# A change to a kernel

A Trainium2 kernel in Tile for eight cores. Each change is traced through the code before it is run; then its result is given, and at the end why.

## The inputs

From the reference program:

~~~python
D_MODEL = 1024
BATCH = 1
SEQ = 1024
DEPTH = 1
N_MEM = 256
EPS = 1e-6
NEG_INF = -1e30
D_FF = 2816
N_HEADS_A = 8
D_QK = 64
D_V = 64
Q_LORA = 256
KV_LORA = 256
N_IDX = 4
D_IDX = 64
TOPK_MAX = 256
Q_BLOCK = 128
CONV_CH = 512
CONV_WIDTH = 31
N_HEADS_M = 4
D_HEAD_M = 128
N_BRANCH = 3
SPLITS = (Q_LORA, KV_LORA, D_IDX, N_IDX, 2 * CONV_CH, N_HEADS_M * D_HEAD_M, N_BRANCH * D_MODEL)
D_IN = sum(SPLITS)
kernel_name = "hybrid_dsa_conformer_memory_block"
_drawn_inputs = setup_float32
def setup_float32(seed: int = 0) -> dict:
    key = jax.random.key(0)
    ks = iter(jax.random.split(key, 40))
    def dense(shape, fan_in):
        return jax.random.normal(next(ks), (DEPTH,) + shape, jnp.float32) * (fan_in ** -0.5)
    def gain(n):
        return 1.0 + 0.02 * jax.random.normal(next(ks), (DEPTH, n), jnp.float32)
    def bias(n):
        return 0.02 * jax.random.normal(next(ks), (DEPTH, n), jnp.float32)
    x = jax.random.normal(next(ks), (BATCH, SEQ, D_MODEL), jnp.float32)
    mem = jax.random.normal(next(ks), (BATCH, N_MEM, D_MODEL), jnp.float32)
    return {
        "x": x, "mem": mem,
        "ffn1_pre_g": gain(D_MODEL), "ffn1_post_g": gain(D_MODEL),
        "ffn1_w_gu": dense((D_MODEL, 2 * D_FF), D_MODEL), "ffn1_w_down": dense((D_FF, D_MODEL), D_FF),
        "mix_pre_g": gain(D_MODEL), "mix_post_g": gain(D_MODEL),
        "w_in": dense((D_MODEL, D_IN), D_MODEL),
        "q_norm_g": gain(Q_LORA), "kv_norm_g": gain(KV_LORA),
        "w_uq": dense((Q_LORA, N_HEADS_A * D_QK), Q_LORA),
        "w_uk": dense((KV_LORA, N_HEADS_A, D_QK), KV_LORA),
        "w_uv": dense((KV_LORA, N_HEADS_A, D_V), KV_LORA),
        "w_idx_q": dense((Q_LORA, N_IDX * D_IDX), Q_LORA),
        "idx_ln_g": gain(D_IDX), "idx_ln_b": bias(D_IDX),
        "w_dsa_o": dense((N_HEADS_A * D_V, D_MODEL), N_HEADS_A * D_V),
        "w_dw": dense((CONV_WIDTH, CONV_CH), CONV_WIDTH), "b_dw": bias(CONV_CH),
        "conv_ln_g": gain(CONV_CH), "conv_ln_b": bias(CONV_CH),
        "w_conv_out": dense((CONV_CH, D_MODEL), CONV_CH),
        "mem_norm_g": gain(D_MODEL),
        "w_mem_kv": dense((D_MODEL, 2 * N_HEADS_M * D_HEAD_M), D_MODEL),
        "w_mem_o": dense((N_HEADS_M * D_HEAD_M, D_MODEL), N_HEADS_M * D_HEAD_M),
        "w_out": dense((D_MODEL, D_MODEL), D_MODEL),
        "ffn2_pre_g": gain(D_MODEL), "ffn2_post_g": gain(D_MODEL),
        "ffn2_w_gu": dense((D_MODEL, 2 * D_FF), D_MODEL), "ffn2_w_down": dense((D_FF, D_MODEL), D_FF),
    }
def setup_float32(seed=0):
    import zlib
    import numpy as np
    out = dict(_drawn_inputs(seed))
    spreads = {}
    factors = {'ffn1_pre_g': 2.982,
     'ffn1_post_g': 4.151,
     'mix_post_g': 11.235,
     'q_norm_g': 4.911,
     'kv_norm_g': 8.0,
     'idx_ln_g': 5.5,
     'idx_ln_b': 5.389,
     'conv_ln_g': 29.592,
     'conv_ln_b': 34.56,
     'mem_norm_g': 8.0,
     'ffn2_pre_g': 23.153,
     'ffn2_post_g': 33.824,
     'b_dw': 5.812}
    for name, (base, spread) in spreads.items():
        noise = np.random.default_rng([zlib.crc32(name.encode()), seed]).standard_normal(out[name].shape)
        drawn = base * np.exp(spread * noise) if base else spread * noise
        out[name] = __import__('jax').numpy.asarray(drawn.astype(out[name].dtype))
    for name, factor in factors.items():
        out[name] = (out[name] * factor).astype(out[name].dtype)
    return out
def setup_inputs():
    return {k: jnp.asarray(v).astype(jnp.bfloat16) for k, v in setup_float32(0).items()}
~~~

## The kernel

This version passes the check below.

~~~python
from contextlib import ExitStack
import concourse.bass as bass
import concourse.tile as tile
from concourse import mybir
from concourse.masks import make_identity
from concourse.libnrt import PhysicalAddress, get_dma_mask_from_physical, logical_to_physical_core_id
from concourse.kernels.custom_comms.operand import DstId, remote_transfer
F32 = mybir.dt.float32
BF = mybir.dt.bfloat16
FH = mybir.dt.float16
I16 = mybir.dt.int16
U16 = mybir.dt.uint16
ACT = mybir.ActivationFunctionType
ALU = mybir.AluOpType
AX = mybir.AxisListType
GROUPS = [list(range(8))]
W_SLOTS = 9
EPS = 1e-6
BIG = float(2.0 ** 100)
TOPK = 256
def routes(arm, ranks, per):
    base = arm.logical - arm.logical % 8
    phys = {r: logical_to_physical_core_id(base + r, arm.node_id_4, trn_type="TRN2") for r in ranks}
    mask = {r: get_dma_mask_from_physical(arm.pa.phys, phys[r]) for r in ranks}
    taken, found = 0, []
    for r in sorted(ranks, key=lambda r: bin(mask[r]).count("1")):
        free = [e for e in range(16) if (mask[r] & ~taken) >> e & 1][:per]
        assert len(free) == per
        m = sum(1 << e for e in free)
        taken |= m
        found.append((r, phys[r], m))
    return found
def input_shard_spec():
    return {"w_mem_kv": (None, None, ("core_a", "core_b", "hbm"))}
def kernel(tc, ins, outs):
    nc = tc.nc
    out = outs[0]
    pid = nc.partition_id()
    with ExitStack() as ctx:
        P = lambda name, bufs=1, **kw: ctx.enter_context(tc.tile_pool(name=name, bufs=bufs, **kw))
        const = P("const")
        wpool = P("w", bufs=W_SLOTS)
        work = P("work")
        ps2 = P("ps2", bufs=1, space=bass.MemoryType.PSUM)
        convp = P("convp")
        ctx.enter_context(tc.manual_schedule())
        body(tc, nc, ins, out, pid, const, wpool, work, ps2, convp)
def body(tc, nc, ins, out, pid, const, wpool, work, ps2, convp):
    mm = nc.tensor.matmul
    def psA():
        return ps2.tile([128, 512], F32, name="psA", tag="A", bufs=2)
    def psB():
        return ps2.tile([128, 1024], F32, name="psB", tag="B", bufs=2)
    def psC(dt=F32, n=512):
        return ps2.tile([128, n], dt, name="psC", tag="C", bufs=2)
    def wk(shape, dt, name, tag=None, bufs=1):
        return work.tile(shape, dt, name=name, tag=tag or name, bufs=bufs)
    def sends_to(cc, arm, targets, per, sem, src, dst):
        out_ = []
        for r, phys, engines in routes(arm, targets, per):
            pa = PhysicalAddress.from_phys(phys)
            out_.append(remote_transfer(dst_ids=[DstId(rid=pa.rid, pnc=pa.pnc)], dma_engine_mask=engines,
                                        remote_sem=sem.sem, src=src, dst=dst))
        return out_
    def send(i, arr, src):
        for arm in tc.SwitchCoreId([mybir.EngineType.Pool]):
            T["cc"].remote_dma_fused(sends_to(T["cc"], arm, range(8), 2, T["cc"].sems[i], src, arr[:, arm.logical % 8, :]))
    def send_shift(i, arr, src):
        n = src.shape[-1]
        for arm in tc.SwitchCoreId([mybir.EngineType.Pool]):
            me, todo = arm.logical % 8, []
            for r, phys, engines in routes(arm, range(8), 2):
                pa = PhysicalAddress.from_phys(phys)
                off = 1 if r < me else 0
                todo.append(remote_transfer(dst_ids=[DstId(rid=pa.rid, pnc=pa.pnc)], dma_engine_mask=engines,
                                            remote_sem=T["cc"].sems[i].sem, src=src, dst=arr[:, (r - me) % 8, off:off + n]))
            T["cc"].remote_dma_fused(todo)
    def send_bc(i, arr, src):
        T["cc"].remote_dma_broadcast_einops(arr, src, remote_sem=T["cc"].sems[i], repeat="R p f -> S p R f")
    def arrive(i, arr):
        T["cc"].wait_inc(T["cc"].sems[i], 16, acquire=[arr])
    xb = wk([128, 1024], BF, "xb", "t1")
    nc.sync.dma_start(out=xb[:], in_=ins["x"][0].rearrange("(p r) d -> r p d", r=8)[bass.ds(pid, 1)].squeeze(0))
    def row_load(name, eng):
        t = wk([128, 1024], BF, "r_" + name, "grow", 4)
        eng.dma_start(out=t[:], in_=ins[name][0].partition_broadcast(128))
        return t
    g_f1 = row_load("ffn1_pre_g", nc.scalar)
    mhalf = const.tile([128, 1], F32, name="mhalf")
    nc.vector.memset(mhalf[:], -0.5)
    warm = const.tile([128, 1], F32, name="warm")
    nc.scalar.activation(warm[:], mhalf[:], ACT.Square)
    ident = const.tile([128, 128], BF, name="ident")
    make_identity(nc, ident[:])
    idh = const.tile([128, 128], FH, name="idh")
    nc.vector.tensor_copy(idh[:], ident[:])
    ones = const.tile([1, 128], BF, name="ones")
    nc.vector.memset(ones[:], 1.0)
    memb = wk([128, 2, 1024], BF, "memb", "z1")
    def keep_warm(n):
        z = psC()
        for i in range(n):
            mm(z[:], lhsT=ident[:], rhs=ident[:].unsqueeze(1).to_broadcast([128, 4, 128]), start=True, stop=True)
    keep_warm(14)
    def wtile():
        t = wpool.tile([128, 2048], BF, name="wt", tag="wt")
        return t[:]
    def w_cols(src, c0, n, t=None):
        t = wtile() if t is None else t
        v = t[:, :8 * n].rearrange("p (k n) -> p k n", k=8)
        nc.sync.dma_start(out=v, in_=src[:, c0:c0 + n].rearrange("(k p) n -> p k n", p=128))
        return v
    def w_rows(src, k0, t=None):
        t = wtile() if t is None else t
        v = t.rearrange("p (k n) -> p k n", k=2)
        nc.sync.dma_start(out=v, in_=src[k0 * 128:(k0 + 2) * 128, :].rearrange("(k p) n -> p k n", p=128))
        return v
    HALF = [slice(0, 512), slice(512, 1024)]
    def rpow(ss, add, more=None):
        m = wk([128, 1], F32, "rm", "rsm", 4)
        if more is None:
            nc.vector.tensor_scalar(m[:], ss, add, None, ALU.add)
        else:
            nc.vector.scalar_tensor_tensor(m[:], ss, add, more, ALU.add, ALU.add)
        r = wk([128, 1], F32, "rr", "rsr", 8)
        nc.gpsimd.tensor_tensor(r[:], m[:], mhalf[:], ALU.pow)
        return r
    def sumsq(src, n):
        junk = wk([128, 1024], BF, "sqj", "sqa")
        ss = wk([128, 1], F32, "ss", "ss", 8)
        nc.scalar.activation(junk[:, :n], src, ACT.Square, accum_out=ss[:])
        return ss
    def transpose8(src, dst, engs):
        for i, e in enumerate(engs):
            tp = psC(FH, 1024)
            tv = tp[:, 0:512].rearrange("p (k n) -> p k n", k=4)
            for k in range(4):
                nc.tensor.transpose(tv[:, k, :], src[:, (4 * i + k) * 128:(4 * i + k + 1) * 128], idh[:])
            if e == "v":
                nc.vector.tensor_copy(dst[:, 4 * i:4 * i + 4, :], tv)
            else:
                nc.scalar.copy(dst[:, 4 * i:4 * i + 4, :], tv)
    def pre_norm(x, g, name, two):
        ss = [wk([128, 1], F32, "ss", "ss", 8) for n in range(2)]
        junk = wk([128, 1024], BF, "sqj", "sqa")
        xg = wk([128, 1024], F32, "xg", "big")
        for n in range(2):
            nc.scalar.activation(junk[:, HALF[n]], x[:, HALF[n]], ACT.Square, accum_out=ss[n][:])
        for n in range(2):
            nc.vector.scalar_tensor_tensor(xg[:, HALF[n]], x[:, HALF[n]], 32.0, g[:, HALF[n]], ALU.mult, ALU.mult)
            if n == 0:
                r = rpow(ss[0][:], 1024.0 * EPS, ss[1][:])
        hi = wk([128, 1024], FH, "hi", "xn")
        nc.vector.tensor_scalar(hi[:, HALF[0]], xg[:, HALF[0]], r[:], None, ALU.mult)
        nc.scalar.activation(hi[:, HALF[1]], xg[:, HALF[1]], ACT.Copy, scale=r[:])
        hT = wk([128, 8, 128], FH, name, "hT")
        transpose8(hi, hT, "va")
        if not two:
            return [hT], None
        lo = wk([128, 1024], FH, "lo", "xl")
        lT = wk([128, 8, 128], FH, name + "l", "lT")
        for n in range(2):
            nc.vector.scalar_tensor_tensor(lo[:, HALF[n]], xg[:, HALF[n]], r[:], hi[:, HALF[n]], ALU.mult, ALU.subtract)
        return [hT, lT], lambda: transpose8(lo, lT, "va")
    def ffn(hts, low, w_gu, w_down, places={}, hooks={}):
        acc = [psA() for n in range(2)]
        pend = []
        def down(i, hh, wd):
            order = [(s, n) for n in range(2) for s in range(2)] if i == 10 else [(s, n) for s in range(2) for n in range(2)]
            for s, n in order:
                mm(acc[n][:], lhsT=hh[:, s, :], rhs=wd[:, s, HALF[n]], start=(i == 0 and s == 0), stop=(i == 10 and s == 1))
        for i in range(11):
            wg = w_cols(w_gu, i * 256, 256, places.get(3 * i))
            wu = w_cols(w_gu, 2816 + i * 256, 256, places.get(3 * i + 1))
            wd = w_rows(w_down, 2 * i, places.get(3 * i + 2))
            gu = ps2.tile([128, 4, 128], F32, name="gu", tag="B", bufs=2)
            nh = len(hts)
            order = [(s, a) for s in range(4) for a in range(nh)]
            for s, a in order:
                if i == 0 and nh == 2 and (s, a) == (0, 1):
                    low()
                w = (wg, wg, wu, wu)[s]
                nk = 6 if a else 8
                for k in range(nk):
                    mm(gu[:, s, :], lhsT=w[:, k, (s % 2) * 128:(s % 2 + 1) * 128], rhs=hts[a][:, k, :],
                       start=(k == 0 and a == 0), stop=(k == nk - 1 and a == nh - 1))
            th = wk([128, 2, 128], F32, "th", "th", 2)
            nc.scalar.activation(th[:], gu[:, 0:2, :], ACT.Tanh, scale=0.5)
            ga = wk([128, 2, 128], F32, "ga", "ga", 2)
            nc.vector.scalar_tensor_tensor(ga[:], th[:], 1.0, gu[:, 0:2, :], ALU.add, ALU.mult)
            hh = wk([128, 2, 128], FH, "hh", "hh", 3)
            nc.vector.tensor_tensor(hh[:], ga[:], gu[:, 2:4, :], ALU.mult)
            pend.append((i, hh, wd))
            if i >= 1:
                down(*pend.pop(0))
            for f in hooks.get(i, ()):
                f()
        down(*pend.pop(0))
        return acc
    def post_norm(acc, x, gp, ysc, osc, out_t):
        ss = [wk([128, 1], F32, "ss", "ss", 8) for n in range(2)]
        junk = wk([128, 1024], BF, "sqj", "sqa")
        t = wk([128, 1024], F32, "pt", "pt")
        for n in range(2):
            nc.scalar.activation(junk[:, HALF[n]], acc[n][:], ACT.Square, accum_out=ss[n][:])
        for n in range(2):
            nc.vector.scalar_tensor_tensor(t[:, HALF[n]], acc[n][:], 32.0 * osc, gp[:, HALF[n]], ALU.mult, ALU.mult)
            if n == 0:
                r = rpow(ss[0][:], 1024.0 * EPS * ysc * ysc, ss[1][:])
        for o, sl in out_t:
            nc.vector.scalar_tensor_tensor(o, t[:, sl], r[:], x[:, sl], ALU.mult, ALU.add)
    def halves(t):
        return [(t[:, HALF[n]], HALF[n]) for n in range(2)]
    hts, low = pre_norm(xb, g_f1, "hT1", True)
    T = {}
    gathers = ExitStack()
    def loads_r():
        T["rows"] = wk([1, 3, 1024], BF, "rows", "gt")
        for i, name in enumerate(("mem_norm_g", "ffn1_post_g", "mix_pre_g")):
            nc.sync.dma_start(out=T["rows"][:, i, :], in_=ins[name][:])
    def row_bcast(i, key):
        T[key] = wk([128, 1024], BF, key, "grow", 4)
        for n in range(2):
            z = psC()
            mm(z[:], lhsT=ones[:], rhs=T["rows"][:, i, HALF[n]], start=True, stop=True)
            nc.scalar.copy(T[key][:, HALF[n]], z[:])
    def loads_m():
        nc.sync.dma_start(out=memb[:], in_=ins["mem"][0].rearrange("(t p) d -> p t d", p=128))
    def loads_a():
        T["wmk"] = wk([128, 8, 128], BF, "wmk", "pm")
        nc.sync.dma_start(out=T["wmk"][:], in_=ins["w_mem_kv"][0].rearrange("(k p) n -> p k n", p=128))
        T["wdw"] = wk([32, 512], BF, "wdw_n")
        nc.sync.dma_start(out=T["wdw"][:31, :], in_=ins["w_dw"][0])
        T["b_dw"] = const.tile([1, 512], BF, name="b_dw")
        nc.sync.dma_start(out=T["b_dw"][:], in_=ins["b_dw"][:])
    def loads_b():
        T["sm_g"] = const.tile([128, 640], BF, name="sm_g")
        for name, c0, n in (("q_norm_g", 0, 256), ("kv_norm_g", 256, 256), ("idx_ln_g", 512, 64), ("idx_ln_b", 576, 64)):
            nc.sync.dma_start(out=T["sm_g"][:, c0:c0 + n], in_=ins[name][0].partition_broadcast(128))
    def loads_c():
        T["wiq"] = const.tile([128, 2, 4, 2, 64], BF, name="wiq")
        for hh in range(2):
            for k in range(2):
                nc.sync.dma_start(out=T["wiq"][:, k, :, hh, :], in_=ins["w_idx_q"][0][k * 128:(k + 1) * 128].rearrange("p (h d) -> p h d", h=4))
        T["wuq"] = const.tile([128, 2, 512], BF, name="wuq")
        nc.sync.dma_start(out=T["wuq"][:], in_=ins["w_uq"][0].rearrange("(k p) n -> p k n", p=128))
    def loads_d():
        T["wuk_n"] = wk([128, 2, 512], BF, "wuk_n", "pmT")
        nc.sync.dma_start(out=T["wuk_n"][:], in_=ins["w_uk"][0].rearrange("(k p) h d -> p k (h d)", p=128))
    def loads_e():
        for hh in range(2):
            for k in range(2):
                nc.sync.dma_start(
                    out=T["wuv"][:, k].rearrange("p (t two) n -> p t two n", two=2)[:, :, hh, hh * 64:(hh + 1) * 64],
                    in_=ins["w_uv"][0].rearrange("(k p) (t two) d -> p k t two d", p=128, two=2)[:, k, :, hh])
    def mem_norm(t):
        if t == 0:
            T["memT"] = wk([128, 8, 256], FH, "memT", "z2")
        ss = sumsq(memb[:, t, :], 1024)
        r = rpow(ss[:], 1024.0 * EPS)
        m1 = wk([128, 1024], F32, "m1", "rl")
        nc.vector.scalar_tensor_tensor(m1[:], memb[:, t, :], 32.0, T["g_mem"][:], ALU.mult, ALU.mult)
        mn = wk([128, 1024], FH, "mn", ("mn", "sqj")[t])
        nc.vector.tensor_scalar(mn[:], m1[:], r[:], None, ALU.mult)
        T["mn%d" % t] = mn
    def mem_t(t):
        transpose8(T["mn%d" % t], T["memT"][:, :, t * 128:(t + 1) * 128], "aa")
    def mem_kv():
        mkp = psC()
        for k in range(8):
            mm(mkp[:, :256], lhsT=T["wmk"][:, k, :], rhs=T["memT"][:, k, :], start=(k == 0), stop=(k == 7))
        T["mk_mine"] = wk([128, 256], FH, "mk_mine")
        nc.scalar.copy(T["mk_mine"][:], mkp[:, :256])
        mk_all, k_all = wk([128, 8, 256], FH, "mk_all"), wk([128, 8, 128], FH, "k_all")
        kv_all, u_all = wk([128, 8, 256], FH, "kv_all"), wk([128, 8, 532], FH, "u_all", "u")
        T["mk_all"], T["k_all"], T["kv_all"], T["u_all"] = mk_all, k_all, kv_all, u_all
        T["cc"] = gathers.enter_context(tc.collective(replica_groups=GROUPS, shared_outs=[mk_all[:], k_all[:], kv_all[:], u_all[:]],
                                                      sems=4, stream="in"))
        send_bc(0, mk_all[:], T["mk_mine"][:])
        arrive(0, mk_all[:])
    def mem_v():
        T["vmp"] = ps2.tile([128, 2, 4, 128], FH, name="vmp", tag="B", bufs=2)
        for m in range(2):
            for h in range(4):
                nc.tensor.transpose(T["vmp"][:, m, h, :], T["mk_all"][:, 4 + h, m * 128:(m + 1) * 128], idh[:])
    def conv_taps():
        wshp = psC()
        for ct in range(4):
            mm(wshp[:, ct * 31:(ct + 1) * 31], lhsT=T["wdw"][:31, ct * 128:(ct + 1) * 128], rhs=ident[:31, :31], start=True, stop=True)
        T["wsh"] = const.tile([128, 4, 31], F32, name="wsh")
        nc.vector.tensor_scalar(T["wsh"][:], wshp[:, :124].rearrange("p (c m) -> p c m", c=4), 0.5, None, ALU.mult)
    def conv_diag(i0, i1):
        if i0 == 0:
            T["diag"] = convp.tile([128, 4, 31, 128], BF, name="diag", tag="diag")
        for i in range(i0, i1):
            ct, m = divmod(i, 31)
            if i % 4 == 3:
                nc.scalar.activation(T["diag"][:, ct, m, :], ident[:], ACT.Copy, scale=T["wsh"][:, ct, m:m + 1])
            else:
                nc.vector.tensor_scalar(T["diag"][:, ct, m, :], ident[:], T["wsh"][:, ct, m:m + 1], None, ALU.mult)
    def uk_transposed():
        ukp = psC(BF, 1024)[:].rearrange("p (t c) -> p t c", t=4)
        for t in range(4):
            for k in range(2):
                nc.tensor.transpose(ukp[:, t, k * 128:(k + 1) * 128], T["wuk_n"][:, k, t * 128:(t + 1) * 128], ident[:])
        wukT = const.tile([128, 4, 256], BF, name="wukT")
        nc.scalar.copy(wukT[:], ukp)
        return wukT
    def masks_pool():
        T["big"] = wk([128, 1032], F32, "big", "big")
        nc.gpsimd.iota(T["big"][:], pattern=[[1, 1032]], base=0, channel_multiplier=-8, allow_small_or_imprecise_dtypes=True)
        T["bcnt"] = const.tile([128, 16, 3], F32, name="bcnt")
        nc.gpsimd.memset(T["bcnt"][:], 1e9)
        T["bval"] = const.tile([128, 16, 3], F32, name="bval")
        nc.gpsimd.memset(T["bval"][:], 0.0)
        for b in range(16):
            nc.gpsimd.memset(T["bval"][:, b, 0:1], float(2 ** b))
            nc.gpsimd.memset(T["bval"][:, b, 2:3], -float(2 ** (b - 1)) if b else -1.0)
        T["u_mine"] = wk([128, 4, 132], FH, "u_mine")
        nc.gpsimd.memset(T["u_mine"][:], 0.0)
        T["qh"] = wk([128, 8, 128], FH, "qh")
        nc.gpsimd.memset(T["qh"][:], 0.0)
        T["wuv"] = const.tile([128, 2, 8, 128], BF, name="wuv")
        nc.gpsimd.memset(T["wuv"][:], 0.0)
    def masks():
        big = T["big"]
        nc01 = wk([128, 1024], BF, "nc01", "mn")
        nc.vector.tensor_scalar(nc01[:], big[:, bass.ds(7 - pid, 1024)], 7.0, None, ALU.is_gt)
        T["kcap"] = wk([128, 1024], I16, "kcap")
        nc.vector.tensor_scalar(T["kcap"][:], nc01[:], -65535.0, 32767.0, ALU.mult, ALU.add)
        T["selm"] = const.tile([128, 8, 8, 16], BF, name="selm")
        nc.vector.tensor_scalar(T["selm"][:], ident[:].rearrange("p (j q) -> p j q", j=8).unsqueeze(2).to_broadcast([128, 8, 8, 16]),
                                -BIG, None, ALU.mult)
    hooks = {
        0: [masks_pool, loads_r],
        2: [loads_m, masks, lambda: row_bcast(0, "g_mem")],
        3: [lambda: row_bcast(1, "gp1")],
        4: [loads_a, lambda: mem_norm(0)],
        5: [lambda: mem_norm(1), conv_taps],
        6: [lambda: mem_t(0), loads_b],
        7: [lambda: mem_t(1)],
        8: [mem_kv],
        9: [loads_d],
    }
    for i in range(5, 10):
        hooks.setdefault(i, []).append(lambda a=(i - 5) * 25: conv_diag(a, min(a + 25, 124)))
    acc = ffn(hts, low, ins["ffn1_w_gu"][0], ins["ffn1_w_down"][0], hooks=hooks)
    w_in = ins["w_in"][0]
    w2 = w_cols(w_in, 512, 68)
    w0 = w_cols(w_in, 0, 256)
    wq = [w_cols(w_in, 1604, 256)]
    w1 = w_cols(w_in, 256, 256)
    wq.append(w_cols(w_in, 1860, 256))
    loads_c()
    wu = [w_cols(w_in, 580 + i * 256, 256) for i in range(2)]
    wu += [w_cols(w_in, 1092 + i * 256, 256) for i in range(2)]
    x1 = wk([128, 1024], F32, "x1")
    mem_v()
    post_norm(acc, xb, T["gp1"], 2.0, 0.5, halves(x1))
    row_bcast(2, "g_mix")
    wukT = uk_transposed()
    keep_warm(10)
    u_mine = T["u_mine"]
    sm_g, wiq, wuq, wuv = T["sm_g"], T["wiq"], T["wuq"], T["wuv"]
    selm, bcnt, bval, kcap, qh, diag = T["selm"], T["bcnt"], T["bval"], T["kcap"], T["qh"], T["diag"]
    mk_all, k_all, kv_all, u_all = T["mk_all"], T["k_all"], T["kv_all"], T["u_all"]
    hts, low = pre_norm(x1, T["g_mix"], "hT2", True)
    hT, lT = hts
    zk = psC()
    zb = [psA() for n in range(2)]
    z_k, z_ckv, z_cq = zk[:, 0:64], zb[0][:, 0:256], zb[1][:, 0:256]
    def proj(dst, h, w, start, stop):
        for k in range(8):
            mm(dst, lhsT=h[:, k, :], rhs=w[:, k, :], start=(start and k == 0), stop=(stop and k == 7))
    def proj_t(dst, w, c):
        for k in range(8):
            mm(dst, lhsT=w[:, k, c * 128:(c + 1) * 128], rhs=hT[:, k, :], start=(k == 0), stop=(k == 7))
    vm = wk([128, 2, 4, 128], FH, "vm")
    nc.scalar.copy(vm[:], T["vmp"][:])
    proj(zk[:, :68], hT, w2, True, False)
    low()
    proj(z_cq, hT, w0, True, False)
    proj(zk[:, :68], lT, w2, False, True)
    proj(z_cq, lT, w0, False, True)
    def gate_weights(i):
        return [w_cols(w_in, 2116 + i * 512 + c * 256, 256) for c in range(2)]
    mark = wk([1, 2, 16], FH, "mark")
    marks = []
    def hold(src):
        nc.sync.dma_start(out=mark[:, len(marks), :], in_=src[0:1, 0:16])
        marks.append(src)
    st6 = wk([128, 6], F32, "st6")
    mv = wk([128, 2], F32, "mv")
    nc.vector.bn_stats(st6[:], z_k)
    nc.vector.bn_aggr(mv[:], st6[:])
    kr = rpow(mv[:, 1:2], EPS)
    widx = wk([128, 4], F32, "widx")
    nc.vector.tensor_copy(widx[:], zk[:, 64:68])
    kn = wk([128, 64], F32, "kn")
    nc.vector.scalar_tensor_tensor(kn[:], z_k, mv[:, 0:1], sm_g[:, 512:576], ALU.subtract, ALU.mult)
    kk = wk([128, 2, 64], FH, "kk")
    for half in range(2):
        nc.vector.scalar_tensor_tensor(kk[:, half, :], kn[:], kr[:], sm_g[:, 576:640], ALU.mult, ALU.add)
    ss_q = sumsq(z_cq, 256)
    rq = rpow(ss_q[:], 256.0 * EPS)
    cq1 = wk([128, 256], F32, "cq1", "cq1", 2)
    nc.vector.scalar_tensor_tensor(cq1[:], z_cq, 16.0, sm_g[:, 0:256], ALU.mult, ALU.mult)
    cqn = wk([128, 2, 256], FH, "cqn")
    nc.vector.tensor_scalar(cqn[:, 0, :], cq1[:], rq[:], None, ALU.mult)
    nc.vector.scalar_tensor_tensor(cqn[:, 1, :], cq1[:], rq[:], cqn[:, 0, :], ALU.mult, ALU.subtract)
    zm = psC()
    zmv = zm[:].rearrange("p (i n) -> p i n", i=4)
    for i in range(2):
        proj_t(zmv[:, i, :], wq[0], i)
    tp = psC(FH, 1024)
    nc.tensor.transpose(tp[:, 0:128], kk[:].rearrange("p a b -> p (a b)"), idh[:])
    kT = wk([128, 128], FH, "kT")
    nc.scalar.copy(kT[:], tp[:, 0:128])
    send(1, k_all[:], kT[:])
    G = {4: gate_weights(4)}
    proj(z_ckv, hT, w1, True, True)
    ss_kv = sumsq(z_ckv, 256)
    rkv = rpow(ss_kv[:], 256.0 * EPS)
    tp = psC(FH, 1024)
    for i in range(4):
        nc.tensor.transpose(tp[:, i * 128:(i + 1) * 128], cqn[:, i // 2, (i % 2) * 128:(i % 2 + 1) * 128], idh[:])
    cqT = wk([128, 4, 128], FH, "cqT")
    nc.vector.tensor_copy(cqT[:], tp[:, 0:512].rearrange("p (i n) -> p i n", i=4))
    hold(cqT[:].rearrange("p i n -> p (i n)"))
    G[5] = gate_weights(5)
    ckv1 = wk([128, 256], F32, "ckv1", "cq1", 2)
    nc.vector.scalar_tensor_tensor(ckv1[:], z_ckv, 16.0, sm_g[:, 256:512], ALU.mult, ALU.mult)
    ckvn = wk([128, 256], FH, "ckvn")
    nc.vector.tensor_scalar(ckvn[:], ckv1[:], rkv[:], None, ALU.mult)
    for i in range(2, 4):
        proj_t(zmv[:, i, :], wq[1], i - 2)
    qmT = wk([128, 4, 128], FH, "qmT")
    nc.scalar.copy(qmT[:], zmv)
    zi = psC()
    ziv = zi[:].rearrange("p (h n) -> p h n", h=4)
    for h in range(4):
        for i in range(4):
            mm(ziv[:, h, :], lhsT=wiq[:, i % 2, h].rearrange("p a b -> p (a b)"), rhs=cqT[:, i, :], start=(i == 0), stop=(i == 3))
    tp = psC(FH, 1024)
    for i in range(2):
        nc.tensor.transpose(tp[:, i * 128:(i + 1) * 128], ckvn[:, i * 128:(i + 1) * 128], idh[:])
    qix = wk([128, 4, 128], FH, "qix")
    nc.scalar.copy(qix[:], ziv)
    nc.vector.tensor_tensor(qix[64:128], ziv[64:128], qix[64:128], ALU.subtract)
    snd = wk([128, 256], FH, "snd")
    nc.scalar.copy(snd[:], tp[:, 0:256])
    send_bc(2, kv_all[:], snd[:])
    arrive(1, k_all[:])
    hold(snd)
    ml = psB()
    for h in range(4):
        mm(ml[:, h * 256:(h + 1) * 256], lhsT=qmT[:, h, :], rhs=mk_all[:, h, :], start=True, stop=True)
    mls = wk([128, 4, 256], F32, "mls", "pt")
    nc.scalar.copy(mls[:], ml[:].rearrange("p (h m) -> p h m", h=4))
    zq = psC()
    zqv = zq[:].rearrange("p (i n) -> p i n", i=4)
    for i in range(4):
        for k in range(2):
            mm(zqv[:, i, :], lhsT=wuq[:, k, i * 128:(i + 1) * 128], rhs=cqT[:, k, :], start=(k == 0), stop=(k == 1))
    zu = [psA() for n in range(2)]
    zuv = [z[:].rearrange("p (i n) -> p i n", i=4) for z in zu]
    qhv = qh[:].rearrange("p (i two) n -> p i two n", two=2)
    nc.scalar.copy(qhv[0:64, :, 0, :], zqv[0:64])
    nc.scalar.copy(qhv[64:128, :, 1, :], zqv[64:128])
    sacc = wk([128, 1024], F32, "sacc", "big")
    def score(h):
        zs = psB()
        for n in range(2):
            mm(zs[:, HALF[n]], lhsT=qix[:, h, :], rhs=k_all[:, n * 4:(n + 1) * 4, :], start=True, stop=True)
        if h == 0:
            nc.vector.tensor_scalar(sacc[:], zs[:], 0.0, widx[:, 0:1], ALU.max, ALU.mult)
        else:
            rl = wk([128, 1024], F32, "rl", ("z2", "rl")[h % 2])
            nc.scalar.activation(rl[:], zs[:], ACT.Relu)
            nc.vector.scalar_tensor_tensor(sacc[:], rl[:], widx[:, h:h + 1], sacc[:], ALU.mult, ALU.add)
    score(0)
    nmx = wk([128, 4], F32, "nmx")
    nc.vector.tensor_reduce(nmx[:], mls[:], AX.X, ALU.max, negate=True)
    msc = 128.0 ** -0.5
    nc.vector.tensor_scalar(nmx[:], nmx[:], msc, None, ALU.mult)
    for i in range(2):
        proj_t(zuv[0][:, i, :], wu[0], i)
    score(1)
    for i in range(2, 4):
        proj_t(zuv[0][:, i, :], wu[1], i - 2)
    score(2)
    for i in range(4, 6):
        proj_t(zuv[1][:, i - 4, :], wu[2], i - 4)
    score(3)
    pm = wk([128, 4, 256], FH, "pm", "pm")
    sm = wk([128, 4], F32, "sm")
    for h in range(4):
        nc.scalar.activation(pm[:, h, :], mls[:, h, :], ACT.Exp, bias=nmx[:, h:h + 1], scale=msc, accum_out=sm[:, h:h + 1])
    for i in range(6, 8):
        proj_t(zuv[1][:, i - 4, :], wu[3], i - 6)
    thu = wk([128, 4, 128], F32, "thu", "bt")
    nc.scalar.activation(thu[:], zuv[1], ACT.Tanh, scale=0.5)
    ua = wk([128, 4, 128], F32, "ua", "by")
    nc.scalar.copy(ua[:], zuv[0])
    nc.gpsimd.tensor_tensor(thu[:], thu[:], ua[:], ALU.mult)
    nc.gpsimd.tensor_tensor(u_mine[:, :, 4:132], thu[:], ua[:], ALU.add)
    send_shift(3, u_all[:], u_mine[:].rearrange("p a b -> p (a b)"))
    amx = wk([128, 1], F32, "amx")
    nc.vector.tensor_reduce(amx[:], sacc[:], AX.X, ALU.max, apply_absolute_value=True)
    nc.vector.tensor_scalar(amx[:], amx[:], 1e-30, 1.0 / 32760.0, ALU.max, ALU.mult)
    ksc = wk([128, 1], F32, "ksc")
    nc.vector.reciprocal(ksc[:], amx[:])
    smr = wk([128, 4], F32, "smr")
    nc.vector.reciprocal(smr[:], sm[:])
    key = wk([128, 1024], I16, "key", "t1")
    nc.vector.scalar_tensor_tensor(key[:].rearrange("p (q r) -> p r q", r=8), sacc[:].rearrange("p (r q) -> p r q", r=8), ksc[:],
                                   kcap[:].rearrange("p (q r) -> p r q", r=8), ALU.mult, ALU.min)
    cand = wk([128, 1], F32, "cand")
    junk3 = wk([128, 16, 3], F32, "junk3")
    def bisect(hi, lo):
        for b in range(hi, lo - 1, -1):
            jk = wk([128, 1024], BF, "jk", "sqj")
            nc.vector.tensor_scalar(jk[:], key[:], bval[:, b, 1:2], 0.0, ALU.is_ge, ALU.add, accum_out=bcnt[:, b, 0:1])
            nc.vector.scalar_tensor_tensor(junk3[:, b, :], bcnt[:, b, :], float(TOPK), bval[:, b, :], ALU.is_ge, ALU.mult,
                                           accum_out=bval[:, b - 1, 1:2] if b else cand[:])
    gt = wk([128, 3, 8, 128], FH, "gt")
    mg = wk([128, 8, 128], F32, "mg", "pt")
    def gate(i):
        wgt = G[i] if i in G else gate_weights(i)
        zg = psC()
        zgv = zg[:].rearrange("p (i n) -> p i n", i=4)
        for j in range(4):
            proj_t(zgv[:, j, :], wgt[j // 2], j % 2)
        nc.scalar.activation(gt[:, i // 2, (i % 2) * 4:(i % 2 + 1) * 4, :], zgv, ACT.Tanh, scale=0.5)
    def branch_out(bi, oT, ws, half, first):
        y = psC()
        yv = y[:].rearrange("p (i n) -> p i n", i=4)
        for j in range(4):
            c = half * 4 + j
            for k in range(4):
                mm(yv[:, j, :], lhsT=ws[k // 2][:, k % 2, c * 128:(c + 1) * 128], rhs=oT[:, k, :], start=(k == 0), stop=(k == 3))
        sl = slice(half * 4, half * 4 + 4)
        if first:
            ys = wk([128, 4, 128], F32, "ys", ("by", "lT")[half])
            nc.scalar.copy(ys[:], yv)
            t = wk([128, 4, 128], F32, "bt", "bt")
            nc.gpsimd.tensor_tensor(t[:], gt[:, bi, sl], ys[:], ALU.mult)
            nc.gpsimd.tensor_tensor(mg[:, sl], t[:], ys[:], ALU.add)
        else:
            t = wk([128, 4, 128], F32, "bt2", ("bt", "by")[half])
            nc.vector.scalar_tensor_tensor(t[:], gt[:, bi, sl], 1.0, yv, ALU.add, ALU.mult)
            nc.gpsimd.tensor_tensor(mg[:, sl], mg[:, sl], t[:], ALU.add)
    bisect(15, 0)
    for h in range(2):
        nc.scalar.activation(pm[:, h, :], pm[:, h, :], ACT.Copy, scale=smr[:, h:h + 1])
        nc.gpsimd.tensor_scalar(pm[:, 2 + h, :], pm[:, 2 + h, :], smr[:, 2 + h:3 + h], None, ALU.mult)
    arrive(2, kv_all[:])
    kvT = wk([128, 2, 1024], FH, "kvT", "z1")
    for i in range(2):
        nc.gpsimd.tensor_copy(kvT[:, i, :].rearrange("p (k r q) -> p k r q", k=8, r=8),
                              kv_all[:, :, i * 128:(i + 1) * 128].rearrange("p r (k q) -> p k r q", q=16))
    arrive(3, u_all[:])
    gathers.close()
    gate(4)
    qlT = wk([128, 2, 8, 8, 16], FH, "qlT")
    for half in range(2):
        zl = psB()
        for h in range(8):
            mm(zl[:, h * 128:(h + 1) * 128], lhsT=wukT[:, h // 2, half * 128:(half + 1) * 128], rhs=qh[:, h, :], start=True, stop=True)
        zlv = zl[:].rearrange("p (h j q) -> p h j q", h=8, j=8)
        for hh in range(2):
            o = qlT[:, half, :, hh * 4:(hh + 1) * 4, :].rearrange("p j h q -> p h j q")
            nc.scalar.activation(o, zlv[:, hh * 4:(hh + 1) * 4], ACT.Copy, scale=0.125)
    gate(5)
    gate(2)
    tp = psC(FH, 1024)
    tv = tp[:].rearrange("p (h m n) -> p h m n", h=4, m=2)
    for h in range(4):
        for m in range(2):
            nc.tensor.transpose(tv[:, h, m, :], pm[:, h, m * 128:(m + 1) * 128], idh[:])
    pmT = wk([128, 4, 2, 128], FH, "pmT", "pmT")
    nc.scalar.copy(pmT[:], tv)
    gate(3)
    zo = psC()
    zov = zo[:].rearrange("p (h n) -> p h n", h=4)
    for h in range(4):
        for m in range(2):
            mm(zov[:, h, :], lhsT=vm[:, m, h, :], rhs=pmT[:, h, m, :], start=(m == 0), stop=(m == 1))
    omT = wk([128, 4, 128], FH, "omT")
    nc.scalar.copy(omT[:], zov)
    wmo = [w_rows(ins["w_mem_o"][0], 2 * i) for i in range(2)]
    for half in range(2):
        branch_out(2, omT, wmo, half, True)
    ckv = wk([128, 8, 256], FH, "ckv", "z2")
    for g in range(2):
        tp = psC(FH, 1024)
        tv = tp[:].rearrange("p (k c) -> p k c", k=4)
        for k in range(4):
            for i in range(2):
                nc.tensor.transpose(tv[:, k, i * 128:(i + 1) * 128], kvT[:, i, (g * 4 + k) * 128:(g * 4 + k + 1) * 128], idh[:])
        nc.scalar.copy(ckv[:, g * 4:(g + 1) * 4, :], tv)
        gate(g)
    zc = psA()
    zcv = zc[:].rearrange("p (c n) -> p c n", c=4)
    def conv(ct):
        for d in range(31):
            a, b = divmod(d, 8)
            c0 = ct * 132 + 4 - a
            mm(zcv[:, ct, :], lhsT=diag[:, ct, 30 - d, :], rhs=u_all[:, b, c0:c0 + 128], start=(d == 0), stop=False)
        mm(zcv[:, ct, :], lhsT=T["b_dw"][:, ct * 128:(ct + 1) * 128], rhs=ones[:], start=False, stop=True)
    loads_e()
    g_cln = wk([128, 2, 512], BF, "g_cln", "grow", 4)
    nc.sync.dma_start(out=g_cln[:, 0, :], in_=ins["conv_ln_g"][0].partition_broadcast(128))
    nc.sync.dma_start(out=g_cln[:, 1, :], in_=ins["conv_ln_b"][0].partition_broadcast(128))
    wco = [w_rows(ins["w_conv_out"][0], 2 * i) for i in range(2)]
    wdo = [w_rows(ins["w_dsa_o"][0], 2 * i) for i in range(2)]
    wo = [w_rows(ins["w_out"][0], 2 * i) for i in range(4)]
    gpm = row_load("mix_post_g", nc.sync)
    g_f2 = row_load("ffn2_pre_g", nc.sync)
    gp2 = row_load("ffn2_post_g", nc.sync)
    eq = wk([128, 1024], BF, "eq", "xn")
    nc.vector.tensor_scalar(eq[:], key[:], cand[:], None, ALU.is_equal)
    cand1 = wk([128, 1], F32, "cand1")
    nc.vector.tensor_scalar(cand1[:], cand[:], 1.0, None, ALU.add)
    sht = wk([128, 16], F32, "sht")
    nc.vector.scalar_tensor_tensor(sht[:], bcnt[:, :, 0], float(TOPK), bcnt[:, :, 0], ALU.is_lt, ALU.mult)
    need = wk([128, 1], F32, "need")
    nc.vector.tensor_reduce(need[:], sht[:], AX.X, ALU.max)
    nc.vector.tensor_scalar(need[:], need[:], -1.0, float(TOPK), ALU.mult, ALU.add)
    nc.vector.scalar_tensor_tensor(need[:], cand[:], -32767.5, need[:], ALU.is_gt, ALU.mult)
    pre = wk([128, 1024], F32, "pre", "big")
    tmp = wk([128, 1024], I16, "tmp", "xl")
    n01 = [wk([128, 512], BF, "n01%d" % c) for c in range(2)]
    def cut(c):
        sl = HALF[c]
        nc.vector.tensor_tensor_scan(pre[:, sl], eq[:, sl], eq[:, sl], pre[:, 511:512] if c else 0.0, ALU.add, ALU.max)
    def cut2(c):
        sl = HALF[c]
        nc.vector.scalar_tensor_tensor(tmp[:, sl], pre[:, sl], need[:], key[:, sl], ALU.is_le, ALU.add)
        nc.vector.tensor_scalar(n01[c][:].rearrange("p (k r q) -> p k r q", k=4, r=8), tmp[:, sl].rearrange("p (k q r) -> p k r q", k=4, q=16),
                                cand1[:], None, ALU.is_lt)
    pj_ = wk([128, 2, 1024], FH, "pj", "mk_all")
    pT_ = wk([128, 2, 1024], FH, "pT", "kv_all")
    oLT = wk([128, 2, 8, 8, 16], FH, "oLT", "rl")
    ORDER = [3, 2, 7, 6, 5, 4, 1, 0]
    S = {}
    def logits(i):
        j = ORDER[i]
        nk = 128 * (j + 1)
        lg = psB()
        for c in range(0, nk, 512):
            c1 = min(c + 512, nk)
            for half in range(2):
                mm(lg[:, c:c1], lhsT=qlT[:, half, j].rearrange("p h q -> p (h q)"), rhs=kvT[:, half, c:c1], start=(half == 0), stop=False)
        for c in range(0, nk, 512):
            c1 = min(c + 512, nk)
            mm(lg[:, c:c1], lhsT=selm[:, j].rearrange("p h q -> p (h q)"), rhs=n01[c // 512][:, 0:c1 - c], start=False, stop=True)
        S[i] = lg
    def soft(i):
        nk = 128 * (ORDER[i] + 1)
        ngm = wk([128, 1], F32, "ngm", "ngm", 3)
        nc.vector.tensor_reduce(ngm[:], S[i][:, :nk], AX.X, ALU.max, negate=True)
        pj = pj_[:, i % 2, :]
        sj = wk([128, 1], F32, "sj", "sj", 3)
        nc.scalar.activation(pj[:, :nk], S[i][:, :nk], ACT.Exp, bias=ngm[:], accum_out=sj[:])
        S[i] = (pj, sj)
    def scale(i):
        nk = 128 * (ORDER[i] + 1)
        pj, sj = S[i]
        rj = wk([128, 1], F32, "rj", "rj", 3)
        nc.vector.reciprocal(rj[:], sj[:])
        nc.vector.tensor_scalar(pj[:, :nk], pj[:, :nk], rj[:], None, ALU.mult)
    def trans(i):
        j = ORDER[i]
        nk = 128 * (j + 1)
        pj = S[i][0]
        tp = psC(FH, 1024)
        for k in range(j + 1):
            nc.tensor.transpose(tp[:, k * 128:(k + 1) * 128], pj[:, k * 128:(k + 1) * 128], idh[:])
        pT = pT_[:, i % 2, :]
        if i % 2 == 0:
            nc.vector.tensor_copy(pT[:, :nk], tp[:, :nk])
        else:
            nc.scalar.copy(pT[:, :nk], tp[:, :nk])
        S[i] = pT
    def olat(i):
        j = ORDER[i]
        ol = psA()
        for half in range(2):
            for k in range(j + 1):
                mm(ol[:, half * 128:(half + 1) * 128], lhsT=ckv[:, k, half * 128:(half + 1) * 128], rhs=S[i][:, k * 128:(k + 1) * 128],
                   start=(k == 0), stop=(k == j))
        src = ol[:, 0:256].rearrange("p (a h q) -> p a h q", a=2, h=8)
        dst = oLT[:, :, :, j, :]
        nc.scalar.copy(dst, src)
    oT = wk([128, 4, 128], FH, "oT")
    mgb = wk([128, 8, 128], FH, "mgb")
    def heads_out(g):
        tok = slice(g * 64, (g + 1) * 64)
        zo = psC()
        zov = zo[:, 0:256].rearrange("p (t n) -> p t n", t=4)
        for t in range(4):
            for i, (hh, half) in enumerate(((0, 0), (0, 1), (1, 0), (1, 1))):
                h = 2 * t + hh
                mm(zov[:, t, :], lhsT=wuv[:, half, h, :], rhs=oLT[:, half, h, g * 4:(g + 1) * 4, :].rearrange("p j q -> p (j q)"), start=(i == 0), stop=(i == 3))
        nc.scalar.copy(oT[:, :, tok], zov)
    def merge(g):
        tok = slice(g * 64, (g + 1) * 64)
        for half in range(2):
            sl = slice(half * 4, half * 4 + 4)
            y = psC()
            yv = y[:, 0:256].rearrange("p (c n) -> p c n", c=4)
            for i in range(4):
                c = half * 4 + i
                for k in range(4):
                    mm(yv[:, i, :], lhsT=wdo[k // 2][:, k % 2, c * 128:(c + 1) * 128], rhs=oT[:, k, tok], start=(k == 0), stop=(k == 3))
            t = wk([128, 4, 64], F32, "bt3", ("pmT", "vm")[half])
            nc.vector.scalar_tensor_tensor(t[:], gt[:, 0, sl, tok], 1.0, yv, ALU.add, ALU.mult)
            nc.vector.tensor_tensor(mgb[:, sl, tok], mg[:, sl, tok], t[:], ALU.add)
    ycT = wk([128, 4, 128], FH, "ycT")
    cT = wk([128, 4, 128], FH, "cT")
    C = {}
    def conv_rows():
        nc.scalar.copy(ycT[:], zcv)
    def conv_stats():
        C["rows"] = rows = psC(FH, 1024)
        for ct in range(4):
            nc.tensor.transpose(rows[:, ct * 128:(ct + 1) * 128], ycT[:, ct, :], idh[:])
        st6 = wk([128, 6], F32, "cst6")
        C["mv"] = mv = wk([128, 2], F32, "cmv")
        nc.vector.bn_stats(st6[:], rows[:, 0:512])
        nc.vector.bn_aggr(mv[:], st6[:])
        C["r"] = rpow(mv[:, 1:2], EPS)
        C["yc"] = wk([128, 512], F32, "yc", "sqj")
        nc.vector.scalar_tensor_tensor(C["yc"][:], rows[:, 0:512], mv[:, 0:1], g_cln[:, 0, :], ALU.subtract, ALU.mult)
        C["yn"] = wk([128, 512], FH, "ycn")
        nc.vector.scalar_tensor_tensor(C["yn"][:], C["yc"][:], C["r"][:], g_cln[:, 1, :], ALU.mult, ALU.add)
    def conv_silu():
        tp = psC(FH, 1024)
        for ct in range(4):
            nc.tensor.transpose(tp[:, ct * 128:(ct + 1) * 128], C["yn"][:, ct * 128:(ct + 1) * 128], idh[:])
        ta = wk([128, 512], F32, "ta", "lT")
        nc.scalar.activation(ta[:], tp[:, 0:512], ACT.Tanh, scale=0.5)
        C["ta"], C["hv"] = ta, wk([128, 512], F32, "hv", "pm")
        nc.scalar.activation(C["hv"][:], tp[:, 0:512], ACT.Copy, scale=0.5)
    def conv_gate():
        nc.vector.scalar_tensor_tensor(cT[:].rearrange("p a b -> p (a b)"), C["ta"][:], 1.0, C["hv"][:], ALU.add, ALU.mult)
    FILL = {
        0: [lambda: conv(3), conv_rows],
        1: [],
        2: [conv_stats],
        3: [conv_silu],
        4: [conv_gate],
        5: [lambda: branch_out(1, cT, wco, 0, False)],
        6: [lambda: branch_out(1, cT, wco, 1, False), lambda: heads_out(1)],
    }
    cut(0)
    cut2(0)
    conv(0)
    conv(1)
    logits(0)
    soft(0)
    logits(1)
    soft(1)
    cut(1)
    conv(2)
    scale(0)
    cut2(1)
    for i in range(8):
        trans(i)
        if i + 2 < 8:
            logits(i + 2)
        if i + 1 < 8:
            scale(i + 1)
        if i + 2 < 8:
            soft(i + 2)
        if i:
            olat(i - 1)
        for f in FILL.get(i, ()):
            f()
    olat(7)
    merge(1)
    heads_out(0)
    keep_warm(2)
    merge(0)
    acc = [psA() for n in range(2)]
    for k, n in [(k, n) for kh in range(2) for n in range(2) for k in range(kh * 4, kh * 4 + 4)]:
            mm(acc[n][:], lhsT=mgb[:, k, :], rhs=wo[k // 2][:, k % 2, HALF[n]], start=(k == 0), stop=(k == 7))
    x2 = x1
    wx = convp.tile([128, 9, 2048], BF, name="wx", tag="diag")
    keep_warm(18)
    post_norm(acc, x1, gpm, 2.0, 1.0, halves(x2))
    hts, low = pre_norm(x2, g_f2, "hT3", False)
    parts = [slice(n * 256, (n + 1) * 256) for n in range(4)]
    every = [wx[:, 5 + n, :].rearrange("p (b c) -> p b c", c=256) for n in range(4)]
    def clear():
        for e in every:
            nc.gpsimd.memset(e, 0.0)
    places = {i: wx[:, i, :] for i in range(9)}
    places.update({18 + i: wx[:, i, :] for i in range(5)})
    acc = ffn(hts, low, ins["ffn2_w_gu"][0], ins["ffn2_w_down"][0], places, hooks={4: [clear]})
    ob = [wk([128, s.stop - s.start], BF, "ob%d" % n, ("t1", "sqj", "xl", "xn")[n]) for n, s in enumerate(parts)]
    rows = out[0].rearrange("(p r) d -> p r d", r=8)
    with tc.collective(replica_groups=GROUPS, shared_outs=every, sems=5, stream="out") as cc:
        passed = cc.remote_sem_update_broadcast(cc.sems[4]).ins
        cc.wait_inc(cc.sems[4], passed.remote_sem_inc(), acquire=every)
        post_norm(acc, x2, gp2, 2.0, 0.5, [(o[:], s) for o, s in zip(ob, parts)])
        for arm in tc.SwitchCoreId([mybir.EngineType.Pool]):
            me = arm.logical % 8
            for n in range(4):
                if me:
                    cc.remote_dma_fused(sends_to(cc, arm, [0], 8, cc.sems[n], ob[n][:], every[n][:, me, :]))
                else:
                    cc.wait_inc(cc.sems[n], 56, acquire=[every[n]])
    for n in range(4):
        nc.scalar.dma_start(out=rows[:, 0, parts[n]], in_=ob[n][:])
        nc.sync.dma_start(out=rows[:, 1:8, parts[n]], in_=every[n][:, 1:8, :])
~~~

## The check

Each version is built for the chip and then run in the instruction-level simulator with its race detector on. The run must end, and the outputs must be finite and agree with the reference within bounds. A version can fail by a data race, a semaphore race, a deadlock, NaN or inf, wrong values, a read of memory that it has not written, or a refusal by the build. The simulator fills memory that was never written with NaN and refuses most reads of bytes that still belong to an earlier tile. Tile gives a tile its slot at its first write; tiles of one tag take their slots in the order in which the code first writes them, while other ready work may be reordered; a deadlock over slots is found when the kernel is built. The race detector takes semaphore waits and drains, with what follows from them, as order. Queue order serves between TensorE's matmuls and transposes, except in the row-tile case below; on another engine it does not order a compute instruction's write after an earlier compute instruction's read, whatever the distance. It also counts as data races, when nothing orders them, two engines on one PSUM bank and 32-partition quadrant, reads included; two matmuls from different row tiles of one tiling mode into one bank and quadrant; and two Pool instructions in which different Q7 cores both read or both write the same 16 partitions, the cores being counted from each operand's start partition. A wait on an engine's compute instruction covers its earlier compute instructions. Most reads of SBUF or PSUM bytes last written under another tensor's name are refused, padding included.

## Change 1, to the kernel above

~~~diff
--- before.py
+++ after.py
@@ -328,9 +328,6 @@
         nc.vector.tensor_scalar(nc01[:], big[:, bass.ds(7 - pid, 1024)], 7.0, None, ALU.is_gt)
         T["kcap"] = wk([128, 1024], I16, "kcap")
         nc.vector.tensor_scalar(T["kcap"][:], nc01[:], -65535.0, 32767.0, ALU.mult, ALU.add)
-        T["selm"] = const.tile([128, 8, 8, 16], BF, name="selm")
-        nc.vector.tensor_scalar(T["selm"][:], ident[:].rearrange("p (j q) -> p j q", j=8).unsqueeze(2).to_broadcast([128, 8, 8, 16]),
-                                -BIG, None, ALU.mult)
     hooks = {
         0: [masks_pool, loads_r],
         2: [loads_m, masks, lambda: row_bcast(0, "g_mem")],
@@ -362,7 +359,7 @@
     keep_warm(10)
     u_mine = T["u_mine"]
     sm_g, wiq, wuq, wuv = T["sm_g"], T["wiq"], T["wuq"], T["wuv"]
-    selm, bcnt, bval, kcap, qh, diag = T["selm"], T["bcnt"], T["bval"], T["kcap"], T["qh"], T["diag"]
+    bcnt, bval, kcap, qh, diag = T["bcnt"], T["bval"], T["kcap"], T["qh"], T["diag"]
     mk_all, k_all, kv_all, u_all = T["mk_all"], T["k_all"], T["kv_all"], T["u_all"]
     hts, low = pre_norm(x1, T["g_mix"], "hT2", True)
     hT, lT = hts
@@ -614,10 +611,6 @@
     nc.sync.dma_start(out=g_cln[:, 1, :], in_=ins["conv_ln_b"][0].partition_broadcast(128))
     wco = [w_rows(ins["w_conv_out"][0], 2 * i) for i in range(2)]
     wdo = [w_rows(ins["w_dsa_o"][0], 2 * i) for i in range(2)]
-    wo = [w_rows(ins["w_out"][0], 2 * i) for i in range(4)]
-    gpm = row_load("mix_post_g", nc.sync)
-    g_f2 = row_load("ffn2_pre_g", nc.sync)
-    gp2 = row_load("ffn2_post_g", nc.sync)
     eq = wk([128, 1024], BF, "eq", "xn")
     nc.vector.tensor_scalar(eq[:], key[:], cand[:], None, ALU.is_equal)
     cand1 = wk([128, 1], F32, "cand1")
@@ -638,11 +631,21 @@
         sl = HALF[c]
         nc.vector.scalar_tensor_tensor(tmp[:, sl], pre[:, sl], need[:], key[:, sl], ALU.is_le, ALU.add)
         nc.vector.tensor_scalar(n01[c][:].rearrange("p (k r q) -> p k r q", k=4, r=8), tmp[:, sl].rearrange("p (k q r) -> p k r q", k=4, q=16),
-                                cand1[:], None, ALU.is_lt)
+                                cand1[:], -BIG, ALU.is_lt, ALU.mult)
+    ORDER = [3, 2, 7, 6, 5, 4, 1, 0]
+    lm = {}
+    def spread(c):
+        for j in ORDER:
+            if j * 128 < c * 512:
+                continue
+            if c == 0:
+                lm[j] = wk([128, 128 * (j + 1)], BF, "lm%d" % j, {7: "k_all", 6: "kcap"}.get(j))
+            w = min(512, 128 * (j + 1) - c * 512)
+            nc.sync.dma_start(out=lm[j][:, c * 512:c * 512 + w].rearrange("(h q) n -> h q n", h=8),
+                              in_=n01[c][16 * j:16 * j + 16, :w].unsqueeze(0).to_broadcast([8, 16, w]))
     pj_ = wk([128, 2, 1024], FH, "pj", "mk_all")
     pT_ = wk([128, 2, 1024], FH, "pT", "kv_all")
     oLT = wk([128, 2, 8, 8, 16], FH, "oLT", "rl")
-    ORDER = [3, 2, 7, 6, 5, 4, 1, 0]
     S = {}
     def logits(i):
         j = ORDER[i]
@@ -651,18 +654,16 @@
         for c in range(0, nk, 512):
             c1 = min(c + 512, nk)
             for half in range(2):
-                mm(lg[:, c:c1], lhsT=qlT[:, half, j].rearrange("p h q -> p (h q)"), rhs=kvT[:, half, c:c1], start=(half == 0), stop=False)
-        for c in range(0, nk, 512):
-            c1 = min(c + 512, nk)
-            mm(lg[:, c:c1], lhsT=selm[:, j].rearrange("p h q -> p (h q)"), rhs=n01[c // 512][:, 0:c1 - c], start=False, stop=True)
+                mm(lg[:, c:c1], lhsT=qlT[:, half, j].rearrange("p h q -> p (h q)"), rhs=kvT[:, half, c:c1], start=(half == 0), stop=(half == 1))
         S[i] = lg
     def soft(i):
         nk = 128 * (ORDER[i] + 1)
         ngm = wk([128, 1], F32, "ngm", "ngm", 3)
-        nc.vector.tensor_reduce(ngm[:], S[i][:, :nk], AX.X, ALU.max, negate=True)
+        nc.vector.tensor_tensor_reduce(out=S[i][:, :nk], in0=S[i][:, :nk], in1=lm[ORDER[i]][:], scale=-1.0, scalar=3e38,
+                                       op0=ALU.add, op1=ALU.min, accum_out=ngm[:])
         pj = pj_[:, i % 2, :]
         sj = wk([128, 1], F32, "sj", "sj", 3)
-        nc.scalar.activation(pj[:, :nk], S[i][:, :nk], ACT.Exp, bias=ngm[:], accum_out=sj[:])
+        nc.scalar.activation(pj[:, :nk], S[i][:, :nk], ACT.Exp, bias=ngm[:], scale=-1.0, accum_out=sj[:])
         S[i] = (pj, sj)
     def scale(i):
         nk = 128 * (ORDER[i] + 1)
@@ -756,6 +757,8 @@
     }
     cut(0)
     cut2(0)
+    spread(0)
+    wo = [w_rows(ins["w_out"][0], 2 * i) for i in range(3)]
     conv(0)
     conv(1)
     logits(0)
@@ -766,6 +769,11 @@
     conv(2)
     scale(0)
     cut2(1)
+    spread(1)
+    wo.append(w_rows(ins["w_out"][0], 6))
+    gpm = row_load("mix_post_g", nc.sync)
+    g_f2 = row_load("ffn2_pre_g", nc.sync)
+    gp2 = row_load("ffn2_post_g", nc.sync)
     for i in range(8):
         trans(i)
         if i + 2 < 8:
~~~

### Trace

1. The diff, hunk by hunk.
   - Hunk 1 removes the const tile `selm`, 2048 bytes per partition.
   - Hunk 2 drops its name from the unpacking.
   - Hunk 3 moves the loads of `wo`, `gpm`, `g_f2` and `gp2` later on the sync queue.
   - Hunk 4 makes `n01` hold 0 or -BIG and adds `spread`, whose tiles `lm0` to `lm7` are filled by SBUF to SBUF DMAs. `lm7` takes tag `k_all` and `lm6` takes tag `kcap`.
   - Hunk 5 drops the mask matmul. `soft` gains `tensor_tensor_reduce`, in place on PSUM tag B, and the Exp gets `scale=-1.0`.
   - Hunks 6 and 7 place `spread(0)`, `spread(1)` and the moved loads.

2. Is any reader of `selm` left? Its only reader was the mask matmul in `logits`, and hunk 5 removes it. Its `stop=True` now sits at `half == 1`, so each column range still opens with `start` and closes once.

3. Does the space hold? `lm0` to `lm5` are 256+512+768+1024+1280+1536 = 5376 bytes. `lm7` is 2048 in a slot of 2048, and `lm6` is 1792 in a slot of 2048.
   - Const without `selm`: 32+32+256+256+256+1024+1280+2048+2048+512+2048+192+192+4096 = 14272.
   - Weights: 9 x 4096 = 36864. `convp`: 9 x 4096 = 36864, set by `wx`.
   - Work tags before the change, padded to 32 bytes, come to 119552. The largest are `u` 8512, `grow` 8192, `gt` 6144 and `big` 4128.
   - The new total is 14272+36864+36864+119552+5376 = 212928. The Trainium skill (SBUF) gives 224 KiB less 16 KiB of scratch, about 208 KiB or 212992.
   - The sum fits with 64 bytes to spare, if nothing unprinted is allocated.

4. Are the reused slots free? `k_all` is last read by the matmuls of `score(3)`, and `kcap` by the instruction that writes `key`. `gathers.close()` ends the collective over `k_all` before `spread(0)`. Both old tiles have no later reader, so Tile's release orders the DMA after them.

5. Can the moved loads deadlock? Number the weight tiles from `wmo`: wmo 0-1, gate(0) 2-3, gate(1) 4-5, `wco` 6-7, `wdo` 8-9, `wo` 10-13. With nine slots, `wo[2]` at 12 replaces tile 3 and `wo[3]` at 13 replaces tile 4. Both are gate weights whose matmuls were issued before `cut(0)`. `g_cln`, `gpm`, `g_f2` and `gp2` fill the four `grow` slots in the former order. `spread(1)` makes the sync queue wait on `cut2(1)`, which needs only DVE work, `soft(0)` and PE work already fed. No cycle appears.

6. Are the mask values right? `cut2` yields 1 x -2^100 or 0 x -2^100, and bf16 holds -2^100. The old matmul added `-BIG` times a 0/1 at partition 16j+q to row (h, q). The view in `spread` intends the same map: `n01[c][16*j:16*j+16]` copied to eight groups of 16 rows.

7. Trips of `spread`. For c=0, j=3 has w = min(512, 512) = 512, j=0 has w = 128, and j=7 has w = 512. For c=1, j below 4 is skipped, j=4 has w = 640-512 = 128, and j=7 has w = 512. As intended regions, these columns cover each `lm[j]` exactly. `soft(0)` and `soft(1)` use j=3 and j=2, which need only `spread(0)`.

8. Is the new DVE instruction legal and equal? It has one PSUM input and one bf16 SBUF input, and an fp32 output in PSUM. The Trainium skill (PSUM) allows one tensor input from PSUM and 4-byte writes there. Read by its argument names, out = -(lg+lm), and the minimum from 3e38 gives -max. The Exp of -out + ngm is then exp(x - max), and a masked element gives exp(-2^100), which is 0. Its in-place write lies between the matmul and the Exp by data dependence, so the bank is not shared at one time.

9. Are the access patterns of the `spread` DMA legal? The destination is `lm[j][:, ...].rearrange("(h q) n -> h q n", h=8)`. With row length R its dims are [16R, 8], [R, 16], [1, w]. The source after `unsqueeze(0).to_broadcast([8, 16, w])` is [0, 8], [R, 16], [1, w] with R = 512. On both sides the second dim steps whole partitions.

10. The Trainium skill (DMA) says that an SBUF-side pattern whose non-leading dim steps whole partitions builds and runs but mis-addresses. The partition comes from dim 0 only, and later steps are applied inside that partition's row. The exemption is a destination walked through a shape register, and no such register appears here.

11. Does merging the dims close this? In arithmetic the destination's h and q could fold into one 128-partition step, since 16R = 16 x R. The source cannot: its h step is 0 and its q step is R. No printed line splits the copy into eight 2-D DMAs.

12. The consequence for j=3, c=0, under that rule. Dim 0 of the destination reaches partitions 0, 16, ..., 112. Its q steps of 512 elements run along those rows past the 1024 bytes of `lm3`, into neighbouring bytes. The source stays on partition 48 and reads past its 1024-byte row of `n01[0]` from q = 1. Partitions 1 to 15 of `lm3` receive nothing, and `soft(0)` reads all 128 through `in1=lm[ORDER[i]][:]`.

13. Is this new to the kernel? The other SBUF-side DMA patterns, such as `every[n][:, 1:8, :]`, `g_cln[:, 0, :]` and `wiq[:, k, :, hh, :]`, keep the partition in dim 0. A flat indexing of the pattern would give the intended copy, so the result depends on the chip's partition rule being applied.

14. Weighing. Space (64 bytes spare), slots, queue order, mask arithmetic and DVE operands all close. The partition step in a later dim of both `spread` operands does not. Under the stated rule it is met on every schedule, at the first `spread(0)` DMA: an access outside the tensor's row, then a read of unwritten `lm` bytes in `soft(0)`. The forecast is a failure as an out-of-bounds or unwritten read, with considerable doubt because a flat reading of the pattern would give the right result.

Verdict before the run: it reads memory that it has not written, or goes out of bounds (chance of passing: 46 in 100).

### Result

The version was refused by the build.

~~~text
ValueError: Not enough space for pool "convp" with 36 kb per partition, max_allocated=0 in MemoryType.SB. There was 35.90625 kb per partition left
Pool allocated at kernel.py:49
~~~

## Trying a fix

The message says that `convp` asks for 36 kb, 36864 bytes per partition from the nine rows of `wx`, and that 35.90625 kb, 36768 bytes, was left: 96 short. The printed tiles of `const`, `w` and `work` come to 14272 + 36864 + 119552 + 5376 = 176064, so under the 212992 limit of step 3 another 160 bytes are likely held by something unprinted. The change set it off: dropping `selm` frees 2048, while `lm0` to `lm5` take new slots of 5376. A repair must free at least 96 bytes without dropping a mask tile. `qix` is 1024 bytes, the size of `lm3`; its tag is used once and its last reader is `score(3)`, whose result feeds `key` and so `n01`. That reuse frees 1024 bytes in one entry.

~~~diff
--- before.py
+++ after.py
@@ -640,5 +640,5 @@
                 continue
             if c == 0:
-                lm[j] = wk([128, 128 * (j + 1)], BF, "lm%d" % j, {7: "k_all", 6: "kcap"}.get(j))
+                lm[j] = wk([128, 128 * (j + 1)], BF, "lm%d" % j, {7: "k_all", 6: "kcap", 3: "qix"}.get(j))
             w = min(512, 128 * (j + 1) - c * 512)
             nc.sync.dma_start(out=lm[j][:, c * 512:c * 512 + w].rearrange("(h q) n -> h q n", h=8),
~~~

The 96 missing bytes become 928 spare. The slot adds no cycle, since every reader of `qix` precedes the values from which `n01` is made. The space refusal may have hidden another fault: the `spread` DMAs step whole partitions in their second dim, which steps 9 to 12 trace to bytes outside the rows. A check that applies that rule would fail the version; a flat reading of the patterns would pass it. `tensor_tensor_reduce` is also unproven so far. Chance of passing: 60 in 100.

The patched version was refused by the build.

~~~text
AssertionError: AP partition dimension must have nonzero step
ant_traceback:   File "test.py", line 546, in test_kernel
_ret = kernel(tc, ins, outs)
File "kernel.py", line 47, in kernel
body(tc, nc, ins, out, pid, const, wpool, work, ps2, convp)
File "kernel.py", line 760, in body
spread(0)
File "kernel.py", line 644, in spread
nc.sync.dma_start(out=lm[j][:, c * 512:c * 512 + w].rearrange("(h q) n -> h q n", h=8),
I-3161:  SP DMACopy wait:S[DVE_88]>=216 wait:S[DMAHW7_88]>=160 out=[sym_ap(lm3_3160)] in=[sym_ap(n010_3148)] queue=qSPDynamicHW mode=Copy oob_is_err=True cce_op=AluOpType.bypass single_packet=False ant_dge_precooked=False  update:S[DMAHW7_88]+=16 layer=timed_kernel
~~~

### A second try, on top of the first

The space refusal is gone and the fault it hid shows: the build now reaches `spread(0)` at line 760. Steps 9 to 12 found the access pattern at fault. The message names the copy into `lm3` from `n010`, and of its two operands only the source has a zero step in front: `n01[c][16 * j:16 * j + 16, :w].unsqueeze(0).to_broadcast([8, 16, w])` has dims [0, 8], [512, 16], [1, w]. The destination leads with [16R, 8], but its second dim steps whole partitions too, so both sides need mending. A repair can keep the 16 rows in dim 0 on both sides and still fill all eight groups. Eight copies of `[16, w]` do this, with plain partition slices. The other printed `partition_broadcast` loads read DRAM and need no change.

~~~diff
--- before.py
+++ after.py
@@ -642,6 +642,6 @@
                 lm[j] = wk([128, 128 * (j + 1)], BF, "lm%d" % j, {7: "k_all", 6: "kcap", 3: "qix"}.get(j))
             w = min(512, 128 * (j + 1) - c * 512)
-            nc.sync.dma_start(out=lm[j][:, c * 512:c * 512 + w].rearrange("(h q) n -> h q n", h=8),
-                              in_=n01[c][16 * j:16 * j + 16, :w].unsqueeze(0).to_broadcast([8, 16, w]))
+            for h in range(8):
+                nc.sync.dma_start(out=lm[j][16 * h:16 * h + 16, c * 512:c * 512 + w], in_=n01[c][16 * j:16 * j + 16, :w])
     pj_ = wk([128, 2, 1024], FH, "pj", "mk_all")
     pT_ = wk([128, 2, 1024], FH, "pT", "kv_all")
~~~

Each copy now steps one row per partition in dim 0 on both sides and stays inside its tile. The eight values of `h` cover partitions 0 to 127, and the columns of step 7 are unchanged, so every element that `soft` reads is written. The sync queue carries 96 copies in place of 12, all waiting only on `cut2`. What remains open is `tensor_tensor_reduce`: its in-place PSUM output, and whether the scale comes before the minimum. Chance of passing: 72 in 100.

The patched version passed the check.

The last run confirms 16 rows per copy and the new instruction in place; no chip ran it. The two patches together cure both faults; they give up the single broadcast DMA per region. `cqn`, also 1024 bytes, could hold `lm3` too.

Two corrections. "a flat reading of the patterns would pass it": the build refused the source. "all waiting only on `cut2`": the printed copy also waits for `DMAHW7_88`.

## Why change 1 failed

The deciding rule is the builder's own: a pool must fit in what the pools before it leave. Before the change the total was 209600, which left room for `convp`.

The second rule comes from the second refusal: an SBUF operand's first dim is its partition dim, and its step may not be zero. The Trainium skill (DMA) adds that an SBUF-side pattern whose later dim steps whole partitions builds but is mis-addressed, save for a destination walked through a shape register; this concerns the destination here as well. Before the change the mask went through `selm` on TensorE, with the partitions in dim 0 of both operands, so neither rule on access patterns was broken. The failing version yields no program, so nothing of it reaches a chip.

The trace in hindsight. Step 3 went wrong. Its sum, 212928, agrees with the printed tiles, but it closed on "The sum fits with 64 bytes to spare, if nothing unprinted is allocated", taking "about 208 KiB" as exactly 212992. The limit met was 212832. So thin a margin against an approximate figure belonged at the head of step 14, which instead listed space among the things that close.

Steps 9 to 12 rightly found that both `spread` operands step partitions in a later dim. Step 9 also wrote the source as [0, 8] first and step 11 said "its h step is 0", yet neither asked whether a zero partition step may be built at all. It may not, so the outcome that step 14 weighed, an out-of-bounds or unwritten read in a run, could not come: two refusals stood before any run. Step 13 went wrong for the same reason where it concluded that "the result depends on the chip's partition rule being applied", and so did the doubt in step 14 that rested on a flat reading: the zero step is refused whichever way the later dims are read. The patched version keeps the partitions in dim 0 of both operands, and its pass bears out steps 6 to 8 on the mask values, the regions and the DVE instruction.

To carry over. When a change adds tiles under new tags and the byte total comes within a few hundred bytes of an approximate limit, treat space as the leading risk, and check which of the new tiles could take slots of dead tiles. Then read dim 0 of each SBUF operand: it is the partition dim, and a broadcast placed in front of it gives it a zero step, which the build refuses.
